# A change to a kernel

A Trainium2 kernel in Tile. Each change is traced through the code before it is run; then its result is given, and at the end why.

## The inputs

From the reference program:

~~~python
D_MODEL = 2048
BATCH = 1
SEQ = 256
DEPTH = 2
N_EVEN = (DEPTH + 1) // 2
N_ODD = DEPTH // 2
DN_ALPHA = (2.0 * DEPTH) ** 0.25
DN_BETA = (8.0 * DEPTH) ** -0.25
LN_EPS = 1e-5
CS_BLOCK = 128
POOL_WIDTH = D_MODEL // 2
POOL_WINDOWS = (2, 4, 8, 16)
POOL_GROUPS = len(POOL_WINDOWS)
POOL_GROUP_DIM = POOL_WIDTH // POOL_GROUPS
SB_HEADS = 8
SB_HEAD_DIM = (D_MODEL - POOL_WIDTH) // SB_HEADS
SB_WIDTH = SB_HEADS * SB_HEAD_DIM
SB_BLOCK = 128
EVEN_IN = POOL_WIDTH + 3 * SB_WIDTH
EVEN_MIX = POOL_WIDTH + SB_WIDTH
SGU_WIDTH = D_MODEL
SGU_GROUPS = 8
SGU_GROUP_DIM = SGU_WIDTH // SGU_GROUPS
SGU_CHUNK = 128
ODD_IN = 2 * SGU_WIDTH
FFN_DIM = 5632
N_EXPERTS = 8
TOP_K = 2
EXPERT_DIM = 1408
kernel_name = 'hybrid_pool_stickbreak_sgu_moe_deepnorm'
_first_inputs = setup_inputs
_narrow_inputs = setup_inputs
~~~

The reference program's inputs, by name, type and shape:

~~~text
x: float32 [1, 256, 2048]
even_w_in: float32 [1, 2048, 4096]
even_pool_w: float32 [1, 4, 256, 256]
even_pool_scale: float32 [1, 1024]
even_w_out: float32 [1, 2048, 2048]
even_ln1_g: float32 [1, 2048]
even_ln1_b: float32 [1, 2048]
even_ffn_w_gu: float32 [1, 2048, 11264]
even_ffn_w_down: float32 [1, 5632, 2048]
even_ln2_g: float32 [1, 2048]
even_ln2_b: float32 [1, 2048]
odd_w_in: float32 [1, 2048, 4096]
odd_sgu_ln_g: float32 [1, 2048]
odd_sgu_ln_b: float32 [1, 2048]
odd_sgu_w: float32 [1, 8, 128, 128]
odd_sgu_b: float32 [1, 8, 128]
odd_w_out: float32 [1, 2048, 2048]
odd_ln1_g: float32 [1, 2048]
odd_ln1_b: float32 [1, 2048]
odd_router: float32 [1, 2048, 8]
odd_moe_w_gu: float32 [1, 8, 2048, 2816]
odd_moe_w_down: float32 [1, 8, 1408, 2048]
odd_ln2_g: float32 [1, 2048]
odd_ln2_b: float32 [1, 2048]
~~~

## The kernel

This version passes the check below.

~~~python
import math
from contextlib import ExitStack
import numpy as np
import concourse.bass as bass
import concourse.tile as tile
from concourse import mybir
F32 = mybir.dt.float32
F32R = mybir.dt.float32r
BF16 = mybir.dt.bfloat16
I32 = mybir.dt.int32
AF = mybir.ActivationFunctionType
ALU = mybir.AluOpType
AX = mybir.AxisListType
P = 128
D = 2048
KC = D // P
NT = 2
CB = 512
NCB = D // CB
WINDOWS = (2, 4, 8, 16)
NEXP = 8
FF_BLOCKS = 5632 // CB
EXP_W = (512, 512, 384)
EXP_KC = 1408 // P
ALPHA = 4.0 ** 0.25
EPS = 1e-5
RSQRT_MAGIC = float(0x5F3759DF)
C_IDENT = 0
C_LT = 128
C_ONE = 256
C_IOTA1 = 384
C_IOTA8 = 512
C_MAIN = 520
C_NSUF = C_MAIN
C_NONE = C_NSUF + 128
C_NEG = C_NONE + 128
C_BAND = C_NEG + 128
C_ALL = C_BAND + 4 * 384
def make_consts():
    c = np.zeros((P, C_ALL), np.float32)
    i = np.arange(P)
    c[:, C_IDENT:C_IDENT + P] = np.eye(P)
    c[:, C_NSUF:C_NSUF + P] = np.where(i[:, None] >= i[None, :], -1.0, 0.0)
    c[:, C_NONE:C_NONE + P] = -1.0
    c[:, C_NEG:C_NEG + P] = np.where(i[:, None] >= i[None, :], -1e30, 0.0)
    c[:, C_LT:C_LT + P] = i[:, None] < i[None, :]
    c[:, C_ONE:C_ONE + P] = 1.0
    c[:, C_IOTA1:C_IOTA1 + P] = i[None, :] + 1
    c[:, C_IOTA8:C_IOTA8 + NEXP] = np.arange(NEXP)[None, :] - NEXP
    pos = np.arange(2 * P)
    for g, w in enumerate(WINDOWS):
        cnt = np.minimum(pos + 1, w).astype(np.float32)
        s, t = pos[:, None], pos[None, :]
        m = np.where((s <= t) & (s > t - w), np.float32(1.0) / cnt[None, :], np.float32(0.0))
        m = (m - np.eye(2 * P, dtype=np.float32)).astype(np.float32)
        o = C_BAND + g * 384
        c[:, o:o + 256] = m[:P]
        c[:, o + 256:o + 384] = m[P:, P:]
    return c
class Trunk:
    def __init__(self, ctx, tc, i, out):
        self.ctx, self.tc, self.nc, self.i, self.out = ctx, tc, tc.nc, i, out
    def pool(self, name, bufs=1, side=None, space=None):
        kw = {} if space is None else {"space": space}
        return self.tc.tile_pool(name=name, bufs=bufs, side=side, **kw)
    def acc(self):
        return self.pacc.tile([P, CB], F32, tag="acc", name="acc")
    def ps(self):
        return self.pps.tile([P, CB], F32, tag="ps", name="ps")
    def unit(self, name, dt=F32R, shape=None):
        return self.punit.tile(shape or [P, 8, P], dt, tag="unit", name=name)
    def after(self, ins, fence):
        if fence is not None:
            self.tc.add_manual_dep(ins.ins, fence.ins.name, mybir.DependencyInfo(
                mybir.DependencyClass.NoSync, mybir.DependencyReason.DATA), reason="order")
    def load_raw(self, src, kc, w, parts=1, tiles=None):
        src = src.rearrange("p (k n) -> p k n", k=kc)
        if tiles is None:
            raw = self.praw.tile([P, kc, w], F32, tag="raw", name="raw")
            tiles = [raw[:, q:q + kc // parts, :] for q in range(0, kc, kc // parts)]
        step = kc // len(tiles)
        for q, r in enumerate(tiles):
            self.nc.sync.dma_start(r, src[:, q * step:(q + 1) * step, :])
        return tiles
    def split(self, tiles, kc, w):
        nc = self.nc
        fence = self.fences.pop(0) if self.fences else None
        wh = self.pw.tile([P, kc, w], F32R, tag="wh", name="wh")
        wl = self.pw.tile([P, kc, w], F32R, tag="wl", name="wl")
        step = kc // len(tiles)
        for q, raw in enumerate(tiles):
            qs = slice(q * step, (q + 1) * step)
            self.after(nc.scalar.copy(wh[:, qs, :], raw), fence)
            self.after(nc.vector.tensor_tensor(wl[:, qs, :], raw, wh[:, qs, :].bitcast(F32), ALU.subtract), fence)
        return wh, wl
    def load_split(self, src, kc, w, parts=1):
        return self.split(self.load_raw(src, kc, w, parts), kc, w)
    def mm3(self, acc, xh, xl, wh, wl, first, last):
        mm = self.nc.tensor.matmul
        mm(acc, xh, wh, start=first, stop=False)
        mm(acc, xh, wl, start=False, stop=False)
        mm(acc, xl, wh, start=False, stop=last)
    def blocks(self, groups, lhs, tiles, w=CB):
        accs = {t: self.acc() for t in tiles}
        n = sum(g[2] for g in groups)
        k0 = 0
        for wh, wl, kc in groups:
            for t in tiles:
                for j in range(kc):
                    k = k0 + j
                    xh, xl = lhs(k, t)
                    self.mm3(accs[t][:, :w], xh, xl, wh[:, j, :], wl[:, j, :], k == 0, k == n - 1)
            k0 += kc
        return accs
    def block(self, groups, lhs, t, w=CB):
        return self.blocks(groups, lhs, [t], w)[t]
    def split_evac(self, src, hi, lo):
        self.nc.scalar.copy(hi, src)
        return self.nc.vector.tensor_tensor(lo, src, hi.bitcast(F32), ALU.subtract)
    def transpose4(self, src, n=4):
        ps = self.ps()
        for j in range(n):
            self.nc.tensor.transpose(ps[:, j * P:(j + 1) * P], src[:, j * P:(j + 1) * P], self.ident)
        return ps
    def load_gb(self, g, b):
        res = []
        for v in (g, b):
            cols = []
            for half in range(2):
                r = self.unit("gb", F32, [P, 1024])
                self.nc.sync.dma_start(r, v[half * 1024:(half + 1) * 1024].partition_broadcast(P))
                cols += [r[:, :CB], r[:, CB:]]
            res.append(cols)
        return res
    def stats_tile(self):
        return self.psm.tile([P, NCB, 6], F32, tag="stats", name="stats", bufs=4)
    def rstd(self, stats):
        nc, s = self.nc, self.psm
        mv = s.tile([P, 2], F32, tag="mv", name="mv", bufs=4)
        nc.vector.bn_aggr(mv, stats)
        v = s.tile([P, 1], F32, tag="lnv", name="lnv", bufs=4)
        y = s.tile([P, 1], F32, tag="lny", name="lny", bufs=4)
        q = s.tile([P, 1], F32, tag="lnq", name="lnq", bufs=4)
        nc.vector.tensor_scalar(v, mv[:, 1:2], EPS, None, ALU.add)
        nc.vector.tensor_scalar(y.bitcast(I32), v.bitcast(I32), -0.5, RSQRT_MAGIC, ALU.mult, ALU.add)
        for _ in range(3):
            nc.vector.scalar_tensor_tensor(q, y, v, y, ALU.mult, ALU.mult)
            nc.vector.tensor_scalar(q, q, -0.5, 1.5, ALU.mult, ALU.add)
            self.last = nc.vector.tensor_tensor(y, y, q, ALU.mult)
        return mv[:, 0:1], y
    def nmr(self, mean, rstd):
        r = self.psm.tile([P, 1], F32, tag="nmr", name="nmr", bufs=4)
        self.nc.vector.scalar_tensor_tensor(r, mean, -1.0, rstd, ALU.mult, ALU.mult)
        return r
    def ln_apply(self, x, mean, rstd, G, B, out=None):
        v = self.nc.vector
        v.scalar_tensor_tensor(x, x, mean, G, ALU.subtract, ALU.mult)
        v.scalar_tensor_tensor(x if out is None else out, x, rstd, B, ALU.mult, ALU.add)
    def add_stats(self, t, n, acc, stats, first):
        nc = self.nc
        hs = self.h[t][:, n * CB:(n + 1) * CB]
        if first:
            nc.vector.scalar_tensor_tensor(hs, hs, ALPHA, acc, ALU.mult, ALU.add)
        else:
            nc.vector.tensor_tensor(hs, hs, acc, ALU.add)
        if stats is not None:
            nc.vector.bn_stats(stats[:, n, :], hs)
    def ln_to_lhs(self, t, stats, which, xT):
        nc = self.nc
        mean, rstd = self.rstd(stats)
        self.fences += [self.last] * (1 if t == 0 else 7)
        gc, bc = self.lncols[:, 2 * which, :], self.lncols[:, 2 * which + 1, :]
        for half in range(2):
            xh = self.unit("xh")
            xl = self.unit("xl")
            for q in range(2):
                n = half * 2 + q
                hs = self.h[t][:, n * CB:(n + 1) * CB]
                nc.vector.tensor_scalar(hs, hs, mean, rstd, ALU.subtract, ALU.mult)
                ps = self.transpose4(hs).rearrange("p (c t) -> p c t", c=4)
                f = self.pln.tile([P, 4, P], F32, tag="lnT", name="lnT")
                for j in range(4):
                    c = n * 4 + j
                    nc.scalar.activation(f[:, j, :], ps[:, j, :], AF.Identity, bias=bc[:, c:c + 1],
                                         scale=gc[:, c:c + 1])
                self.split_evac(f, xh[:, q * 4:q * 4 + 4, :], xl[:, q * 4:q * 4 + 4, :])
            xT[t, half] = (xh, xl)
    def finish_h(self, G, B):
        v = self.nc.vector
        def piece(t, n, fence):
            hs = self.h[t][:, n * CB:(n + 1) * CB]
            self.after(v.tensor_tensor(hs, hs, G[n], ALU.mult), fence)
            v.tensor_tensor(hs, hs, B[n], ALU.add)
        self.todo = [(t, n, piece) for n in range(NCB) for t in range(NT)]
    def flush(self, fence, k=2):
        for _ in range(min(k, len(self.todo))):
            t, n, piece = self.todo.pop(0)
            piece(t, n, fence)
    @staticmethod
    def lhs_of(xT):
        def lhs(k, t):
            xh, xl = xT[t, k // 8]
            return xh[:, k % 8, :], xl[:, k % 8, :]
        return lhs
    def even_mixer(self):
        nc, i = self.nc, self.i
        xT = {}
        first = []
        def load_x(t, half):
            xh, xl = self.unit("x0h"), self.unit("x0l")
            raw = self.praw.tile([P, 8, P], F32, tag="raw", name="xraw")
            nc.sync.dma_start(raw, i["xT"][t, half].rearrange("p (k n) -> p k n", k=8))
            for q in range(2):
                qs = slice(q * 4, q * 4 + 4)
                self.split_evac(raw[:, qs, :], xh[:, qs, :], xl[:, qs, :])
            xT[t, half] = (xh, xl)
        for kg in range(4):
            if kg % 2 == 0:
                load_x(0, kg // 2)
            first.append((*self.load_split(i["even_w_in"][0, kg], 4, CB, parts=2 if kg == 0 else 1), 4))
            if kg % 2 == 0:
                load_x(1, kg // 2)
        self.load_consts()
        lhs = self.lhs_of(xT)
        with self.pool("att", side="right") as pa:
            self.pa = pa
            self.ca = pa.tile([P, C_ALL - C_MAIN], F32, tag="ca", name="ca", bufs=1)
            self.band = self.ca[:, C_BAND - C_MAIN:]
            self.nsuf = self.ca[:, 0:P]
            self.none = self.ca[:, P:2 * P]
            self.poolw = pa.tile([P, 4, 2, 256], F32, tag="poolw", name="poolw", bufs=1)
            self.pscale = pa.tile([P, 8], F32, tag="pscale", name="pscale", bufs=1)
            self.negm = pa.tile([P, P], BF16, tag="negm", name="negm", bufs=1)
            self.identb = pa.tile([P, P], BF16, tag="identb", name="identb", bufs=1)
            self.mixA = None
            self.mixP = None
            v = {}
            qk = {}
            for n in range(8):
                groups = first if n == 0 else [
                    (*self.load_split(i["even_w_in"][n, kg], 4, CB), 4) for kg in range(4)]
                if n == 2:
                    nc.sync.dma_start(self.ca, i["consts"][:, C_MAIN:C_ALL])
                    nc.vector.tensor_copy(self.negm, self.ca[:, 2 * P:3 * P])
                    nc.vector.tensor_copy(self.identb, self.ident)
                    nc.sync.dma_start(self.poolw, i["even_pool_w"].rearrange("p (g c d) -> p g c d", g=4, c=2))
                    nc.sync.dma_start(self.pscale, i["even_pool_scale"])
                if n == 0:
                    for t in range(NT):
                        v[t] = self.unit("v", F32, [P, 1024])
                if 2 <= n < 6:
                    qk[n] = self.unit("qkT", F32, [P, 4, 2 * P])
                if n == 6:
                    self.p = {}
                both = self.blocks(groups, lhs, range(NT)) if n == 0 else None
                for t in range(NT):
                    acc = both[t] if n == 0 else self.block(groups, lhs, t)
                    if n < 2:
                        nc.scalar.copy(v[t][:, n * CB:(n + 1) * CB], acc)
                    elif n < 6:
                        tok = pa.tile([P, CB], F32, tag="tok", name="tok", bufs=2)
                        nc.scalar.mul(tok, acc, 1.0 / math.sqrt(P) if n % 2 == 0 else 1.0)
                        ps = self.transpose4(tok).rearrange("p (c t) -> p c t", c=4)
                        nc.vector.tensor_copy(qk[n][:, :, t * P:(t + 1) * P], ps)
                    else:
                        p = pa.tile([P, CB], F32, tag="p", name="p", bufs=3)
                        nc.scalar.copy(p, acc)
                        self.p[t] = p
                        self.pool_mixer(n - 6, t)
                if n in (3, 5):
                    self.attention((n - 3) // 2, qk[n - 1], qk[n], v)
        mixA, mixP = self.mixA, self.mixP
        def mlhs(k, t):
            m = mixA if k < 8 else mixP
            return m[t][0][:, k % 8, :], m[t][1][:, k % 8, :]
        return mlhs
    def attention(self, half, qT, kT, v):
        nc, pa = self.nc, self.pa
        if self.mixA is None:
            self.mixA = {t: (self.unit("mAh"), self.unit("mAl")) for t in range(NT)}
        W = 3 * P
        for hl in range(4):
            head = half * 4 + hl
            Z = self.ps()
            mm = nc.tensor.matmul
            mm(Z[:, 0:256], kT[:, hl, 0:P], qT[:, hl, :], start=True, stop=False, skip_group_check=True)
            mm(Z[:, 256:W], kT[:, hl, P:], qT[:, hl, P:], start=False, stop=False, skip_group_check=True)
            mm(Z[:, 0:P], self.identb, self.negm, start=False, stop=False, skip_group_check=True)
            mm(Z[:, 256:W], self.identb, self.negm, start=False, stop=False, skip_group_check=True)
            L = pa.tile([P, W], F32, tag="attL", name="attL", bufs=2)
            nc.scalar.activation(L, Z[:, :W], AF.Abs)
            nc.scalar.activation(L, L, AF.Exp, scale=-1.0)
            nc.scalar.activation(L, L, AF.Ln, bias=1.0)
            nc.vector.scalar_tensor_tensor(L, Z[:, :W], 0.0, L, ALU.max, ALU.add)
            mm(Z[:, :W], self.nsuf, L, start=False, stop=False, skip_group_check=True)
            mm(Z[:, P:256], self.none, L[:, 256:W], start=False, stop=True, skip_group_check=True)
            a = pa.tile([P, W], F32, tag="atta", name="atta", bufs=2)
            nc.scalar.activation(a, Z[:, :W], AF.Exp)
            O = self.ps()
            hs = slice(head * P, (head + 1) * P)
            mm(O[:, 0:256], v[0][:, hs], a[:, 0:256], start=True, stop=False, skip_group_check=True)
            mm(O[:, P:256], v[1][:, hs], a[:, 256:W], start=False, stop=True, skip_group_check=True)
            for t in range(NT):
                hi, lo = self.mixA[t]
                self.split_evac(O[:, t * P:(t + 1) * P], hi[:, head, :], lo[:, head, :])
    def pool_mixer(self, n, t):
        nc, pa = self.nc, self.pa
        mm = nc.tensor.matmul
        if self.mixP is None:
            self.mixP = {}
        if t not in self.mixP:
            self.mixP[t] = (self.unit("mPh"), self.unit("mPl"))
        hi, lo = self.mixP[t]
        for gl in range(2):
            g = n * 2 + gl
            bo = g * 384
            ps = self.ps()
            for c in range(2):
                cs = slice(gl * 256 + c * P, gl * 256 + (c + 1) * P)
                o = ps[:, c * P:(c + 1) * P]
                if t == 0:
                    mm(o, self.p[0][:, cs], self.band[:, bo:bo + P], start=c == 0, stop=True, skip_group_check=True)
                else:
                    mm(o, self.p[0][:, cs], self.band[:, bo + P:bo + 256], start=c == 0, stop=False,
                       skip_group_check=True)
                    mm(o, self.p[1][:, cs], self.band[:, bo + 256:bo + 384], start=False, stop=True,
                       skip_group_check=True)
            dT = pa.tile([P, 2, P], F32, tag="dT", name="dT", bufs=2)
            nc.scalar.copy(dT, ps[:, 0:256].rearrange("p (c t) -> p c t", c=2))
            y = self.ps()
            for d in range(2):
                for c in range(2):
                    mm(y[:, d * P:(d + 1) * P], self.poolw[:, g, c, d * P:(d + 1) * P], dT[:, c, :],
                       start=d == 0 and c == 0, stop=c == 1, skip_group_check=True)
            for d in range(2):
                ch = g * 2 + d
                sc = self.pscale[:, ch:ch + 1]
                ys = y[:, d * P:(d + 1) * P]
                nc.scalar.mul(hi[:, ch, :], ys, sc)
                nc.vector.scalar_tensor_tensor(lo[:, ch, :], ys, sc, hi[:, ch, :].bitcast(F32),
                                               ALU.mult, ALU.subtract)
    def out_proj(self, w, lhs, g, b, router=None):
        stats = [self.stats_tile() for _ in range(NT)]
        for n in range(NCB):
            groups = [(*self.load_split(w[n, kg], 4, CB), 4) for kg in range(4)]
            if n == NCB - 1:
                G, B = self.load_gb(g, b)
                if router is not None:
                    self.load_ahead()
            for t in range(NT):
                acc = self.block(groups, lhs, t)
                self.add_stats(t, n, acc, stats[t], True)
                if router is not None:
                    if n > 0:
                        router(t, n - 1)
                    if n == NCB - 1:
                        router(t, n)
        return stats, G, B
    def ffn(self, xT, G, B):
        nc, i = self.nc, self.i
        lhs = self.lhs_of(xT)
        stats = [self.stats_tile() for _ in range(NT)]
        with self.pool("ffn", side="right") as pf:
            def gate_up(j):
                accs = {}
                hT = {}
                for u in range(2):
                    groups = [(*self.load_split(i["even_ffn_gu"][j, u, kg], 4, CB), 4) for kg in range(4)]
                    for t in range(NT):
                        accs[u, t] = self.block(groups, lhs, t)
                        if j == 1 or (j == 0 and u == 1):
                            self.flush(self.lo_ins)
                        if u == 1:
                            hT[t] = self.swiglu(pf, accs[0, t], accs[1, t], CB, 4, "f")
                return hT
            def down(j, hT, last):
                groups = [(*self.load_split(i["even_ffn_down"][j, n], 4, CB), 4) for n in range(NCB)]
                order = [(t, n) for t in range(NT) for n in range(NCB)] if last else \
                        [(t, n) for n in range(NCB) for t in range(NT)]
                G = B = None
                if last:
                    G, B = self.load_gb(i["even_ln2_g"], i["even_ln2_b"])
                for t, n in order:
                    acc = self.block([groups[n]], lambda k, t: (hT[t][0][:, k, :], hT[t][1][:, k, :]), t)
                    self.add_stats(t, n, acc, stats[t] if last else None, j == 0)
                return G, B
            prev = None
            self.finish_h(G, B)
            self.lo_ins = None
            for j in range(FF_BLOCKS):
                hT = gate_up(j)
                if prev is not None:
                    down(j - 1, prev, False)
                prev = hT
            G, B = down(FF_BLOCKS - 1, prev, True)
        return stats, G, B
    def swiglu(self, pf, gate, up, w, nch, tag):
        nc = self.nc
        s = self.pln.tile([P, CB], F32, tag="lnT", name="silu")
        nc.scalar.activation(s[:, :w], gate[:, :w], AF.Silu)
        nc.vector.tensor_tensor(s[:, :w], s[:, :w], up[:, :w], ALU.mult)
        ps = self.transpose4(s, nch)
        hi = pf.tile([P, 4, P], F32R, tag="hTh", name="hTh", bufs=4)
        lo = pf.tile([P, 4, P], F32R, tag="hTl", name="hTl", bufs=4)
        pv = ps[:, :w].rearrange("p (c t) -> p c t", c=nch)
        self.lo_ins = self.split_evac(pv, hi[:, :nch, :], lo[:, :nch, :])
        return hi, lo
    def sgu(self, xT, G0, B0):
        nc, i = self.nc, self.i
        lhs = self.lhs_of(xT)
        mix = {}
        with self.pool("sgu", side="right") as pg:
            wT = pg.tile([P, 8, P], F32, tag="sguw", name="sguw", bufs=1)
            bB = pg.tile([P, 8, P], F32, tag="sgub", name="sgub", bufs=1)
            v = {(t, hf): pg.tile([P, 1024], F32, tag="sguv", name="sguv", bufs=4)
                 for t in range(NT) for hf in range(2)}
            mT = {}
            self.finish_h(G0, B0)
            stats = [self.stats_tile() for _ in range(NT)]
            G = B = None
            for n in range(8):
                groups = [(*self.load_split(i["odd_w_in"][n, kg], 4, CB), 4) for kg in range(4)]
                if n == 1:
                    nc.sync.dma_start(wT, i["odd_sgu_w"].rearrange("p (g t) -> p g t", g=8))
                    nc.sync.dma_start(bB.rearrange("p g t -> p (g t)"), i["odd_sgu_b"].partition_broadcast(P))
                    nc.gpsimd.affine_select(wT, wT, pattern=[[0, 8], [1, P]], compare_op=ALU.is_ge, fill=0.0,
                                            base=0, channel_multiplier=-1)
                if n == 3:
                    G, B = self.load_gb(i["odd_sgu_ln_g"], i["odd_sgu_ln_b"])
                for t in range(NT):
                    acc = self.block(groups, lhs, t)
                    if n < 4:
                        vs = v[t, n // 2][:, (n % 2) * CB:(n % 2 + 1) * CB]
                        nc.scalar.activation(vs, acc, AF.Gelu_apprx_tanh)
                        bs = nc.vector.bn_stats(stats[t][:, n, :], vs)
                        if n in (1, 2):
                            self.flush(bs)
                        if n == 3:
                            mean, rstd = self.rstd(stats[t])
                            for q in range(4):
                                vs = v[t, q // 2][:, (q % 2) * CB:(q % 2 + 1) * CB]
                                self.ln_apply(vs, mean, rstd, G[q], B[q])
                                ps = self.ps()
                                for j in range(4):
                                    c = q * 4 + j
                                    nc.tensor.matmul(ps[:, j * P:(j + 1) * P],
                                                     v[t, q // 2][:, (c % 8) * P:(c % 8 + 1) * P],
                                                     wT[:, c // 2, :], start=True, stop=True)
                                if q % 2 == 0:
                                    mT[t, q // 2] = self.unit("mT", F32)
                                nc.vector.tensor_tensor(
                                    mT[t, q // 2][:, (q % 2) * 4:(q % 2) * 4 + 4, :].rearrange(
                                        "p (g c) t -> p g c t", c=2),
                                    ps.rearrange("p (g c t) -> p g c t", g=2, c=2),
                                    bB[:, q * 2:q * 2 + 2, :].unsqueeze(2).to_broadcast([P, 2, 2, P]),
                                    ALU.add)
                    else:
                        q = n - 4
                        u = pg.tile([P, CB], F32, tag="sguu", name="sguu", bufs=2)
                        nc.scalar.activation(u, acc, AF.Gelu_apprx_tanh)
                        ps = self.transpose4(u).rearrange("p (c t) -> p c t", c=4)
                        m = self.pln.tile([P, 4, P], F32, tag="lnT", name="sgum")
                        cs = slice((q % 2) * 4, (q % 2) * 4 + 4)
                        nc.vector.tensor_tensor(m, ps, mT[t, q // 2][:, cs, :], ALU.mult)
                        if q % 2 == 0:
                            mix[t, q // 2] = (self.unit("mxh"), self.unit("mxl"))
                        hi, lo = mix[t, q // 2]
                        self.split_evac(m, hi[:, cs, :], lo[:, cs, :])
        return self.lhs_of(mix)
    def router_prep(self, pm):
        nc, i = self.nc, self.i
        self.gR = pm.tile([P, KC, NEXP], F32, tag="gR", name="gR", bufs=1)
        bR = pm.tile([P, KC, NEXP], F32, tag="bR", name="bR", bufs=1)
        cols = pm.tile([P, 2, KC], F32, tag="rcols", name="rcols", bufs=1)
        red = pm.tile([P, 2 * NEXP], F32, tag="rred", name="rred", bufs=1)
        self.rows = pm.tile([P, 2 * NEXP], F32, tag="rrows", name="rrows", bufs=1)
        nc.sync.dma_start(bR, i["odd_router"].rearrange("p (k e) -> p k e", k=KC))
        nc.sync.dma_start(cols, i["ln_cols"][:, 4 * KC:].rearrange("p (a c) -> p a c", a=2))
        for a, dst in ((0, self.gR), (1, bR)):
            nc.vector.tensor_tensor(dst, bR, cols[:, a, :].unsqueeze(2).to_broadcast([P, KC, NEXP]), ALU.mult)
            nc.vector.tensor_reduce(red[:, a * NEXP:(a + 1) * NEXP], dst.rearrange("p k e -> p e k"), AX.X, ALU.add)
        ps = self.ps()
        nc.tensor.matmul(ps[:, :2 * NEXP], self.c[:, C_ONE:C_ONE + P], red, start=True, stop=True)
        nc.vector.tensor_copy(self.rows, ps[:, :2 * NEXP])
        self.lg = self.acc()
    def router_step(self, t, n):
        nc = self.nc
        ps = self.transpose4(self.h[t][:, n * CB:(n + 1) * CB])
        rT = self.pln.tile([P, CB], F32, tag="lnT", name="rT")
        nc.scalar.copy(rT, ps)
        for j in range(4):
            k = n * 4 + j
            nc.tensor.matmul(self.lg[:, t * NEXP:(t + 1) * NEXP], rT[:, j * P:(j + 1) * P], self.gR[:, k, :],
                             start=k == 0 and t == 0, stop=k == KC - 1, skip_group_check=True)
    def load_ahead(self):
        self.ahead = []
        for u in range(2):
            for kg in range(4):
                n = u * 4 + kg
                tiles = None
                if 4 <= n < 7:
                    tiles = [self.unit("ahead", F32, [P, 2, CB]) for _ in range(2)]
                elif n == 7:
                    tiles = [self.pm.tile([P, 4, P], F32, tag="hTh", name="ahead", bufs=4).rearrange(
                        "p a b -> p (a b)").unsqueeze(1) for _ in range(4)]
                self.ahead.append(self.load_raw(self.i["odd_moe_gu"][0, u, kg], 4, CB, tiles=tiles))
        tiles = [self.pm.tile([P, 4, P], F32, tag="hTl", name="ahead", bufs=4).rearrange(
            "p a b -> p (a b)").unsqueeze(1) for _ in range(4)]
        self.ahead.append(self.load_raw(self.i["odd_moe_gu"][0, 2, 0], 4, CB, tiles=tiles))
    def moe(self, pm, stats, G, B):
        nc, tc, i = self.nc, self.tc, self.i
        xtok = {}
        sel, pos1, gg = {}, {}, {}
        mm = nc.tensor.matmul
        for t in range(NT):
            gg[t] = pm.tile([P, 2 * P], F32R, tag="gg", name="gg", bufs=2)
            nc.vector.tensor_copy(gg[t][:, :P], self.ident)
            nc.gpsimd.memset(gg[t][:, P:].bitcast(F32), 0.0)
        for t in range(NT):
            mean, rstd = self.rstd(stats[t])
            if t == 0:
                self.fences += [self.last]
            nmr = self.nmr(mean, rstd)
            lrow = pm.tile([P, NEXP], F32, tag="lrow", name="lrow", bufs=2)
            logits = pm.tile([P, NEXP], F32, tag="logits", name="logits", bufs=2)
            nc.vector.scalar_tensor_tensor(lrow, self.rows[:, :NEXP], nmr, self.rows[:, NEXP:],
                                           ALU.mult, ALU.add)
            nc.vector.scalar_tensor_tensor(logits, self.lg[:, t * NEXP:(t + 1) * NEXP], rstd, lrow,
                                           ALU.mult, ALU.add)
            sel[t], gates = self.top2(logits)
            if t == 1:
                self.fences += [self.last] * 3
            gv = gg[t][:, P:P + 2 * NEXP].rearrange("p (e s) -> p e s", s=2)
            nc.scalar.copy(gv[:, :, 0], gates)
            nc.vector.tensor_tensor(gv[:, :, 1], gates, gv[:, :, 0].bitcast(F32), ALU.subtract)
            pp = self.ps()
            mm(pp[:, :NEXP], self.c[:, C_LT:C_LT + P], sel[t], start=True, stop=t == 0)
            if t == 1:
                mm(pp[:, :NEXP], self.c[:, C_ONE:C_ONE + P], sel[0], start=False, stop=True)
            pos1[t] = pm.tile([P, NEXP], F32, tag="pos1", name="pos1", bufs=2)
            nc.vector.scalar_tensor_tensor(pos1[t], pp[:, :NEXP], 1.0, sel[t], ALU.add, ALU.mult)
            for half in range(2):
                xtok[t, half] = (self.unit("xth", shape=[P, 1024]), self.unit("xtl", shape=[P, 1024]))
            for n in range(NCB):
                hs = self.h[t][:, n * CB:(n + 1) * CB]
                if t:
                    nc.scalar.activation(hs, hs, AF.Identity, bias=nmr, scale=rstd)
                    nc.vector.tensor_tensor(hs, hs, G[n], ALU.mult)
                    nc.vector.tensor_tensor(hs, hs, B[n], ALU.add)
                else:
                    self.ln_apply(hs, mean, rstd, G[n], B[n])
                xh, xl = xtok[t, n // 2]
                cs = slice((n % 2) * CB, (n % 2 + 1) * CB)
                nc.scalar.copy(xh[:, cs], hs)
                nc.gpsimd.tensor_tensor(xl[:, cs], hs, xh[:, cs].bitcast(F32), ALU.subtract)
        cnt = self.ps()
        mm(cnt[:, :NEXP], self.c[:, C_ONE:C_ONE + P], sel[0], start=True, stop=False)
        mm(cnt[:, :NEXP], self.c[:, C_ONE:C_ONE + P], sel[1], start=False, stop=True)
        most = pm.tile([P, 1], I32, tag="most", name="most", bufs=1)
        nc.vector.tensor_reduce(most, cnt[:, :NEXP], AX.X, ALU.max)
        fstats = [self.stats_tile() for _ in range(NT)]
        gat = self.gather(xtok, [pos1[t][:, 0:2] for t in range(NT)], gg, 0, 0)
        for q in range(4):
            gat[3](q)
        for e in range(NEXP):
            cur = gat
            hT = self.expert_up(e, cur, e % 2)
            step = None
            if e % 2 and e + 1 < NEXP:
                gat = self.gather(xtok, [pos1[t][:, e + 1:e + 3] for t in range(NT)], gg, e + 1, 0)
                step = gat[3]
            self.expert_down(e, cur, e % 2, hT, e == 0, fstats if e == NEXP - 1 else None, step)
        G, B = self.load_gb(i["odd_ln2_g"], i["odd_ln2_b"])
        most_v = nc.values_load(most[0:1, 0:1], min_val=0, max_val=2 * P)
        with tc.If(most_v > P):
            pr = pm.tile([P, NT, NEXP], F32, tag="pr", name="pr", bufs=1)
            for t in range(NT):
                nc.vector.tensor_copy(pr[:, t, :], pos1[t])
            with tc.For_i(0, NEXP) as e:
                gat = self.gather(xtok, [pr[:, t, 0:1] for t in range(NT)], gg, 0, P, num=1)
                for q in range(4):
                    gat[3](q)
                hT = self.expert_up(e, gat, 0)
                self.expert_down(e, gat, 0, hT, False, None)
                sh = pm.tile([P, NT, 3 * NEXP], F32, tag="sh", name="sh", bufs=1)
                for t in range(NT):
                    gv = gg[t][:, P:P + 2 * NEXP]
                    nc.vector.tensor_copy(sh[:, t, :NEXP], pr[:, t, :])
                    nc.vector.tensor_copy(sh[:, t, NEXP:], gv.bitcast(F32))
                    nc.vector.tensor_copy(pr[:, t, 0:NEXP - 1], sh[:, t, 1:NEXP])
                    nc.vector.tensor_copy(gv[:, 0:2 * NEXP - 2], sh[:, t, NEXP + 2:3 * NEXP])
            for t in range(NT):
                for n in range(NCB):
                    nc.vector.bn_stats(fstats[t][:, n, :], self.h[t][:, n * CB:(n + 1) * CB])
        k = 0
        for t in range(NT):
            mean, rstd = self.rstd(fstats[t])
            nmr = self.nmr(mean, rstd)
            for n in range(NCB):
                hs = self.h[t][:, n * CB:(n + 1) * CB]
                if k % 3 == 2:
                    self.ln_apply(hs, mean, rstd, G[n], B[n])
                else:
                    nc.scalar.activation(hs, hs, AF.Identity, bias=nmr, scale=rstd)
                    nc.vector.tensor_tensor(hs, hs, G[n], ALU.mult)
                    nc.gpsimd.tensor_tensor(hs, hs, B[n], ALU.add)
                nc.sync.dma_start(self.out[t * P:(t + 1) * P, n * CB:(n + 1) * CB], hs)
                k += 1
    def top2(self, logits):
        nc, s = self.nc, self.pm
        vec = nc.vector
        def small(tag, w=NEXP):
            return s.tile([P, w], F32, tag=tag, name=tag, bufs=2)
        m8 = small("m8")
        vec.max(m8, logits)
        eq = small("eq")
        i8 = self.c[:, C_IOTA8:C_IOTA8 + NEXP]
        idx = small("idx", 1)
        ohs = []
        for r in range(2):
            if r == 0:
                vec.tensor_scalar(eq, logits, m8[:, 0:1], None, ALU.is_equal)
            else:
                vec.scalar_tensor_tensor(eq, logits, m8[:, 1:2], ohs[0], ALU.is_equal, ALU.is_gt)
            vec.tensor_tensor(eq, eq, i8, ALU.mult)
            vec.tensor_reduce(idx, eq, AX.X, ALU.min)
            oh = small(f"oh{r}")
            vec.tensor_scalar(oh, i8, idx, None, ALU.is_equal)
            ohs.append(oh)
        ex = small("ex", 1)
        w1 = small("w1", 1)
        w2 = small("w2", 1)
        vec.tensor_tensor(ex, m8[:, 1:2], m8[:, 0:1], ALU.subtract)
        nc.scalar.activation(ex, ex, AF.Exp)
        vec.tensor_scalar(w1, ex, 1.0, None, ALU.add)
        vec.reciprocal(w1, w1)
        vec.tensor_tensor(w2, ex, w1, ALU.mult)
        sel = small("sel")
        gates = small("gates")
        self.last = vec.tensor_tensor(sel, ohs[0], ohs[1], ALU.add)
        vec.tensor_scalar(gates, ohs[0], w1, None, ALU.mult)
        vec.scalar_tensor_tensor(gates, ohs[1], w2, gates, ALU.mult, ALU.add)
        return sel, gates
    def gather(self, xtok, pos, gg, e, offset, num=2):
        nc, pm = self.nc, self.pm
        mm = nc.tensor.matmul
        Dt = []
        for t in range(NT):
            d = pm.tile([P, 2, P], F32R, tag="Dt", name="Dt", bufs=2)[:, :num, :]
            for p in range(num):
                if offset:
                    nc.vector.tensor_scalar(d[:, p, :], self.iota1, float(offset), pos[t][:, p:p + 1],
                                            ALU.add, ALU.is_equal)
                else:
                    nc.vector.tensor_scalar(d[:, p, :], self.iota1, pos[t][:, p:p + 1], None, ALU.is_equal)
            Dt.append(d)
        xe = {}
        us = {}
        def quarter(q):
            for part in range(2):
                if q % (3 - num) == 0:
                    us[part] = self.unit("xe", shape=[P, (3 - num) * 4, num * P])
                u = us[part][:, q % (3 - num) * 4:q % (3 - num) * 4 + 4, :]
                for r in range(2):
                    ps = self.ps()
                    for j in range(2):
                        o = ps[:, j * num * P:(j + 1) * num * P]
                        c = q * 4 + r * 2 + j
                        cs = slice((c % 8) * P, (c % 8 + 1) * P)
                        for t in range(NT):
                            mm(o, xtok[t, c // 8][part][:, cs], Dt[t].rearrange("p a b -> p (a b)"),
                               start=j == 0 and t == 0, stop=t == 1, skip_group_check=True)
                    nc.scalar.copy(u[:, r * 2:r * 2 + 2, :],
                                   ps[:, :2 * num * P].rearrange("p (c t) -> p c t", c=2))
                xe[q, part] = u
        DTs, gss = [], []
        for p in range(num):
            ps = self.ps()
            for t in range(NT):
                mm(ps[:, t * 256:(t + 1) * 256], Dt[t][:, p, :], gg[t], start=t == 0, stop=True,
                   skip_group_check=True)
            DT = pm.tile([P, NT, P], F32R, tag="DT", name="DT", bufs=3)
            pv = ps.rearrange("p (a b) -> p a b", a=2)
            nc.scalar.copy(DT, pv[:, :, 0:P])
            gs = pm.tile([P, 1], F32, tag="gs", name="gs", bufs=4)
            nc.vector.tensor_reduce(gs, pv[:, :, P + 2 * (e + p):P + 2 * (e + p) + 2], AX.XY, ALU.add)
            DTs.append(DT)
            gss.append(gs)
        return xe, DTs, gss, quarter
    def expert_up(self, e, gat, p):
        i, pm = self.i, self.pm
        xe = gat[0]
        def lhs(k, t):
            ts = slice(p * P, (p + 1) * P)
            return xe[k // 4, 0][:, k % 4, ts], xe[k // 4, 1][:, k % 4, ts]
        hT = []
        for b, w in enumerate(EXP_W):
            accs = []
            for u in range(2):
                groups = []
                for kg in range(4):
                    if b < 2:
                        src = i["odd_moe_gu"][e, b * 2 + u, kg]
                    else:
                        src = i["odd_moe_gu2"][e, u, kg]
                    raw = self.ahead.pop(0) if self.ahead else self.load_raw(src, 4, w)
                    groups.append((*self.split(raw, 4, w), 4))
                accs.append(self.block(groups, lhs, 0, w))
            hT.append(self.swiglu(pm, accs[0], accs[1], w, w // P, "m"))
        return hT
    def expert_down(self, e, gat, p, hT, first, stats, step=None):
        nc, i, pm = self.nc, self.i, self.pm
        DT, gs = gat[1][p], gat[2][p]
        def lhs(k, t):
            return hT[k // 4][0][:, k % 4, :], hT[k // 4][1][:, k % 4, :]
        for n in range(NCB):
            if step is not None:
                step(n)
            groups = []
            for kg, kc in enumerate((4, 4, 3)):
                o = kg * 4 * CB * P
                src = i["odd_moe_down"][e, n][o:o + kc * CB * P].rearrange("(p m) -> p m", p=P)
                groups.append((*self.load_split(src, kc, CB), kc))
            acc = self.block(groups, lhs, 0)
            yh = pm.tile([P, CB], F32R, tag="yh", name="yh", bufs=2)
            yl = pm.tile([P, CB], F32R, tag="yl", name="yl", bufs=1)
            nc.scalar.mul(yh, acc, gs)
            nc.vector.scalar_tensor_tensor(yl, acc, gs, yh.bitcast(F32), ALU.mult, ALU.subtract)
            for t in range(NT):
                ps = self.ps()
                nc.tensor.matmul(ps, DT[:, t, :], yh, start=True, stop=False)
                nc.tensor.matmul(ps, DT[:, t, :], yl, start=False, stop=True)
                self.add_stats(t, n, ps, None if stats is None else stats[t], first)
    def load_consts(self):
        nc, i = self.nc, self.i
        nc.sync.dma_start(self.c, i["consts"][:, 0:C_MAIN])
        nc.sync.dma_start(self.lncols, i["ln_cols"][:, :4 * KC].rearrange("p (a c) -> p a c", a=4))
    def build(self):
        nc, ctx, i = self.nc, self.ctx, self.i
        e = ctx.enter_context
        pc = e(self.pool("const"))
        self.psm = e(self.pool("small"))
        self.pln = e(self.pool("ln", 2))
        self.praw = e(self.pool("raw", 4))
        self.pw = e(self.pool("w", 4))
        self.punit = e(self.pool("units", 18))
        self.pacc = e(self.pool("acc", 4, space=bass.MemoryType.PSUM))
        self.pps = e(self.pool("ps", 4, space=bass.MemoryType.PSUM))
        self.c = pc.tile([P, C_MAIN], F32, tag="c", name="c")
        self.fences = []
        self.lncols = pc.tile([P, 4, KC], F32, tag="lncols", name="lncols")
        self.ident = self.c[:, C_IDENT:C_IDENT + P]
        self.iota1 = self.c[:, C_IOTA1:C_IOTA1 + P]
        nc.scalar.preload_act_table_set("natural_log_exp_and_others")
        mlhs = self.even_mixer()
        ph = e(self.pool("h", side="right"))
        self.h = [ph.tile([P, D], F32, tag=f"h{t}", name=f"h{t}") for t in range(NT)]
        for t in range(NT):
            nc.sync.dma_start(self.h[t], i["x"][t * P:(t + 1) * P, :])
        stats, G, B = self.out_proj(i["even_w_out"], mlhs, i["even_ln1_g"], i["even_ln1_b"])
        xT = {}
        for t in range(NT):
            self.ln_to_lhs(t, stats[t], 0, xT)
        stats, G, B = self.ffn(xT, G, B)
        xT = {}
        for t in range(NT):
            self.ln_to_lhs(t, stats[t], 1, xT)
        mlhs = self.sgu(xT, G, B)
        pm = e(self.pool("moe", side="right"))
        self.pm = pm
        self.router_prep(pm)
        stats, G, B = self.out_proj(i["odd_w_out"], mlhs, i["odd_ln1_g"], i["odd_ln1_b"], self.router_step)
        self.moe(pm, stats, G, B)
def trunk_kernel(tc, i, out):
    with ExitStack() as ctx:
        Trunk(ctx, tc, i, out).build()
def pack_cols(w, cols, kgroups, width):
    kc = w.shape[0] // (P * kgroups)
    v = np.stack([w[:, c:c + width] for c in cols])
    v = v.reshape(len(cols), kgroups, kc, P, width)
    return np.ascontiguousarray(v.transpose(0, 1, 3, 2, 4)).reshape(len(cols), kgroups, P, kc * width)
def layouts(x, even_w_in, even_pool_w, even_pool_scale, even_w_out, even_ln1_g, even_ln1_b,
            even_ffn_w_gu, even_ffn_w_down, even_ln2_g, even_ln2_b,
            odd_w_in, odd_sgu_ln_g, odd_sgu_ln_b, odd_sgu_w, odd_sgu_b, odd_w_out,
            odd_ln1_g, odd_ln1_b, odd_router, odd_moe_w_gu, odd_moe_w_down,
            odd_ln2_g, odd_ln2_b):
    a = {}
    x2 = np.ascontiguousarray(x[0])
    a["x"] = x2
    a["xT"] = np.ascontiguousarray(
        x2.reshape(NT, P, 2, 8, P).transpose(0, 2, 4, 3, 1)).reshape(NT, 2, P, 8 * P)
    a["consts"] = make_consts()
    cols = [3072, 3584, 1024, 2048, 1536, 2560, 0, 512]
    a["even_w_in"] = pack_cols(even_w_in[0], cols, 4, CB)
    a["even_pool_w"] = np.ascontiguousarray(
        even_pool_w[0].reshape(4, 2, P, 256).transpose(2, 0, 1, 3)).reshape(P, 4 * 2 * 256)
    a["even_pool_scale"] = np.ascontiguousarray(even_pool_scale[0].reshape(8, P).T)
    wo = pack_cols(even_w_out[0], range(0, D, CB), 4, CB)
    a["even_w_out"] = np.ascontiguousarray(wo[:, [2, 3, 0, 1]])
    for n, v in (("even_ln1_g", even_ln1_g), ("even_ln1_b", even_ln1_b), ("even_ln2_g", even_ln2_g),
                 ("even_ln2_b", even_ln2_b), ("odd_ln1_g", odd_ln1_g), ("odd_ln1_b", odd_ln1_b),
                 ("odd_ln2_g", odd_ln2_g), ("odd_ln2_b", odd_ln2_b),
                 ("odd_sgu_ln_g", odd_sgu_ln_g), ("odd_sgu_ln_b", odd_sgu_ln_b)):
        a[n] = np.ascontiguousarray(v[0])
    ff = FF_BLOCKS * CB
    cols = [c for j in range(FF_BLOCKS) for c in (j * CB, ff + j * CB)]
    a["even_ffn_gu"] = pack_cols(even_ffn_w_gu[0], cols, 4, CB).reshape(FF_BLOCKS, 2, 4, P, 4 * CB)
    wd = even_ffn_w_down[0].reshape(FF_BLOCKS, 4, P, NCB, CB)
    a["even_ffn_down"] = np.ascontiguousarray(wd.transpose(0, 3, 2, 1, 4)).reshape(FF_BLOCKS, NCB, P, 4 * CB)
    a["odd_w_in"] = pack_cols(odd_w_in[0], [2048, 2560, 3072, 3584, 0, 512, 1024, 1536], 4, CB)
    a["ln_cols"] = np.ascontiguousarray(np.stack(
        [v[0].reshape(KC, P).T for v in (even_ln1_g, even_ln1_b, even_ln2_g, even_ln2_b, odd_ln1_g, odd_ln1_b)],
        axis=1)).reshape(P, 6 * KC)
    a["odd_sgu_w"] = np.ascontiguousarray(odd_sgu_w[0].transpose(2, 0, 1)).reshape(P, 8 * P)
    a["odd_sgu_b"] = np.ascontiguousarray(odd_sgu_b[0].reshape(8 * P))
    a["odd_w_out"] = pack_cols(odd_w_out[0], range(0, D, CB), 4, CB)
    a["odd_router"] = np.ascontiguousarray(
        odd_router[0].reshape(KC, P, NEXP).transpose(1, 0, 2)).reshape(P, KC * NEXP)
    ed = EXP_KC * P
    gu = odd_moe_w_gu[0]
    a["odd_moe_gu"] = np.stack([pack_cols(gu[x], [0, ed, CB, ed + CB], 4, CB) for x in range(NEXP)])
    a["odd_moe_gu2"] = np.stack([pack_cols(gu[x], [2 * CB, ed + 2 * CB], 4, EXP_W[2]) for x in range(NEXP)])
    wd = odd_moe_w_down[0].reshape(NEXP, EXP_KC, P, NCB, CB)
    a["odd_moe_down"] = np.concatenate(
        [np.ascontiguousarray(wd[:, k:k + kc].transpose(0, 3, 2, 1, 4)).reshape(NEXP, NCB, P * kc * CB)
         for k, kc in ((0, 4), (4, 4), (8, 3))], axis=2)
    return a
def build_nc(shapes):
    import concourse.bacc as bacc
    nc = bacc.Bacc("TRN2", target_bir_lowering=False, num_devices=1, dynamic_dma_scratch_size=1024)
    i = {n: nc.dram_tensor(f"in_{n}_dram", s, F32, kind="ExternalInput").ap() for n, s in shapes.items()}
    out = nc.dram_tensor("out_0_dram", (NT * P, D), F32, kind="ExternalOutput").ap()
    with tile.TileContext(nc) as tc:
        trunk_kernel(tc, i, out)
    return nc
def kernel(**inputs):
    from concourse.bass_utils import run_bass_kernel_spmd as run
    a = layouts(**{n: np.asarray(v) for n, v in inputs.items()})
    nc = build_nc({n: v.shape for n, v in a.items()})
    r = run(nc, [{f"in_{n}_dram": v for n, v in a.items()}], core_ids=[0])
    return r.results[0]["out_0_dram"].reshape(1, NT * P, D)
~~~

## The check

Each version is built for the chip and then run in the instruction-level simulator with its race detector on. The run must end, and the outputs must be finite and agree with the reference within bounds. A version can fail by a data race, a semaphore race, a deadlock, NaN or inf, wrong values, a read of memory that it has not written, or a refusal by the build. The simulator fills memory that was never written with NaN and refuses most reads of bytes that still belong to an earlier tile. Tile gives a tile its slot at its first write; tiles of one tag take their slots in the order in which the code first writes them, while other ready work may be reordered; a deadlock over slots is found when the kernel is built.

## Change 1, to the kernel above

~~~diff
--- before.py
+++ after.py
@@ -741,8 +741,8 @@
         pc = e(self.pool("const"))
         self.psm = e(self.pool("small"))
         self.pln = e(self.pool("ln", 2))
-        self.praw = e(self.pool("raw", 4))
-        self.pw = e(self.pool("w", 4))
+        self.praw = e(self.pool("raw", 6))
+        self.pw = e(self.pool("w", 3))
         self.punit = e(self.pool("units", 18))
         self.pacc = e(self.pool("acc", 4, space=bass.MemoryType.PSUM))
         self.pps = e(self.pool("ps", 4, space=bass.MemoryType.PSUM))
~~~

### Trace

1. The diff has one hunk, in `build`.
   - `self.praw = e(self.pool("raw", 6))`: tag `raw` goes from 4 slots to 6.
   - `self.pw = e(self.pool("w", 3))`: tags `wh` and `wl` go from 4 slots to 3 each.
   - No shape, index, operand, PSUM pool or hand-made dependency changes.

2. Space. One `raw`, `wh` or `wl` slot is at most 4 x 512 x 4 = 8192 bytes per partition. Before: 4 + 4 + 4 = 12 slots, 98304 bytes. After: 6 + 3 + 3 = 12 slots, 98304 bytes. The sum does not move, so the allocation total closes.

3. Does the deeper `raw` pool break anything? Each raw tile is written by `dma_start(r, src...)` and read by the scalar copy and vector subtract in `split`, or by `split_evac` in `load_x`. In `load_ahead`, n = 0 to 3 pass `tiles=None` and hold four raw slots, while the others use `unit`, `hTh` or `hTl`. Four held out of six leaves more room than before. This closes.

4. Does a four-group list survive three `wh` slots where one block consumes it? In `expert_up`, `self.block(groups, lhs, 0, w)` reads group 0 for j = 0 to 3 and never returns to it. Slot 0 frees, group 3 is split into it, and the block finishes. `expert_down` loads only three groups. Both close.

5. Where two token tiles share the list, as in `out_proj`, `gate_up`, `sgu` and `even_mixer` with n > 0, group 0 is read by block t=0 and again by block t=1. Group 3's `wh` needs group 0's slot, so t=1 must read group 0 before t=0 reads group 3. The `acc` order is t=0, then t=1. The t=0 tile is first written with group 0 at k=0, so t=1's tile may then be first written with group 0 too. Its matmuls are ready and can move ahead of t=0's group 3. In `gate_up` at u=1, accs (0,0), (0,1), (1,0) and (1,1) need exactly four slots, which exist. In the odd `out_proj`, `self.lg` holds one, leaving three for two. No cycle is forced here, only reordering. For n=0, `blocks` runs t inside each group, which is easier still.

6. `down` with `last` False: the order is (0,0), (1,0), (0,1), (1,1) and so on, written (t,n). Each group serves two adjacent blocks. Group 0 is done after two blocks and frees its slot for group 3. This closes.

7. `down(FF_BLOCKS - 1, prev, True)`: `order = [(t, n) for t in range(NT) for n in range(NCB)] if last`. The blocks run (0,0), (0,1), (0,2), (0,3), (1,0), (1,1), (1,2), (1,3), each with `[groups[n]]` alone. The list `groups = [... for n in range(NCB)]` splits four pairs first.
   - Slots: groups[0], [1] and [2] take the three `wh` slots (and the three `wl` slots). groups[3] must wait for one of them.
   - groups[0] is read by (0,0) and (1,0), groups[1] by (0,1) and (1,1), groups[2] by (0,2) and (1,2). A release depends on all accessors, so none frees until a t=1 block has run.

8. Can (1,0) be pulled ahead, as in step 5? Each block calls `self.acc()` and first writes it with `start=first`. All these tiles carry tag `acc`, and tiles of one tag are first written in code order. (1,0)'s acc therefore comes after (0,3)'s acc. The first write of (0,3)'s acc is the matmul at k=0 that reads `groups[3]`'s `wh`. Unlike step 5, the earlier accumulator cannot be opened without the missing group.
   - Cycle: the split of groups[3] waits for the release of groups[0], [1] or [2]. That release waits for block (1,0), (1,1) or (1,2). Those wait for the first write of (0,3)'s acc, which waits for the split of groups[3].
   - Could freeing `acc` slots help? `add_stats` drains (0,0) to (0,2), so slots are free, but the order remains. With four `w` slots groups[3] fits at once and the cycle is absent.

9. Could earlier holders leave a spare slot? The pool has three in all, and groups[0] to [2] precede groups[3] in the tag and are all still live. The extra `raw` slots let groups[3]'s DMA land but provide no `wh` slot.

10. Remaining places: the fences in `ln_to_lhs` and `moe` tie splits to `rstd` or `top2` results, whose producers do not need those splits. The `For_i` body uses single-block lists. Neither adds a fault.

11. Ranking: the two-tile blocks of step 5 only need reordering. The last `down` is a slot cycle on every schedule, met when the build schedules the end of the FFN and before any simulated run. The forecast is a deadlock over the `wh`/`wl` slots, found at build.

Verdict before the run: it deadlocks (chance of passing: 4 in 100).

### Result

The version deadlocked.

~~~text
DeadlockException: Deadlock detected!
Tile wh_6501 (needed by I-6503, InstTensorCopy from kernel.py::93) is waiting for a slot of tag 'wh' (without tag= or offset=, a tile's tag is its name) of pool 'w' (bufs=3); all of that tag's slots are held by wh_6483, wh_6489, wh_6495.
Tile raw_6921 (needed by I-6922, InstDMACopy from kernel.py::83) is waiting for a slot of tag 'raw' (without tag= or offset=, a tile's tag is its name) of pool 'raw' (bufs=6); all of that tag's slots are held by raw_6499, raw_6789, raw_6795, raw_6801, raw_6807, raw_6915.
If the tiles on a line above must be live at the same time, raise bufs= for their tag or give some of them another tag.
  line 839, in kernel: nc = build_nc({n: v.shape for n, v in a.items()})
  line 833, in build_nc: with tile.TileContext(nc) as tc:
~~~

## Trying a fix

Steps 7 and 8 found this. `wh_6483`, `wh_6489` and `wh_6495` fit `groups[0]` to `groups[2]` of the last `down`, and `wh_6501` fits `groups[3]`, still holding its source `raw_6499`. `raw_6921` waits in `sgu`, downstream. A repair must release one group before block (0,3).

~~~diff
--- before.py
+++ after.py
@@ -376,5 +376,5 @@
             def down(j, hT, last):
                 groups = [(*self.load_split(i["even_ffn_down"][j, n], 4, CB), 4) for n in range(NCB)]
-                order = [(t, n) for t in range(NT) for n in range(NCB)] if last else \
+                order = [(t, 0) for t in range(NT)] + [(t, n) for t in range(NT) for n in range(1, NCB)] if last else \
                         [(t, n) for n in range(NCB) for t in range(NT)]
                 G = B = None
~~~

Blocks (0,0) and (1,0) now come first, so `groups[0]` releases its `wh` and `wl` slots for `groups[3]`; groups 1 to 3 then fill exactly three slots. All eight blocks and their statistics remain, and no space total changes. The remaining risk is a hidden deadlock after the FFN, chiefly in the odd `out_proj`, where `self.lg` leaves three `acc` slots; its two token blocks need only two, so success is likely. Chance of passing: 89 in 100.

The patched version passed the check.

The run confirms that reading `groups[0]` in (0,0) and (1,0) first lets the list fit three slots. The patch cures the fault for the check (not run on a chip) and keeps both pool sizes. It gives up the strict token order: (1,0) now precedes (0,1). "A repair must release one group" is too strict: with `self.pool("w", 4)` all four pairs fit, as they do in the version before the change, which has four `raw` slots. Beside six `raw` slots it would not fit the memory. The 14 slots of 8192 bytes, `units` (73728), `h` (16384), `ln` (4096), `hTh` and `hTl` (16384), and `yh` and `yl` (6144) alone come to 231424 bytes per partition. The Trainium skill's page "SBUF — State Buffer" gives 224 KiB, 229376 bytes. The printed code shows no other place to mend.

## Why change 1 failed

The deciding rule is the one the check states: tiles of one tag are first written in the order in which the code writes them. It holds the `acc` tile of (1,0) behind that of (0,3), though no data passes between the two blocks. Before the change, `self.pool("w", 4)` protected these lines, since all four pairs fitted at once.

On a chip. The build stops while the instructions are being ordered, so no program exists and nothing reaches a chip.

The trace in hindsight. Steps 7 and 8 decided it and hold. The space recount agrees: 12 slots of 8192 bytes, 98304 bytes, before and after; `load_ahead` holds four `raw` tiles, and `expert_down` splits three groups. The patched version also settles step 5 for the build: `even_mixer`, both `out_proj` calls, `gate_up` and `sgu` get through with three slots, the odd `out_proj` even while `self.lg` holds one `acc` slot. The single-block lists of the experts were ordered too. Whether the simulated run entered `tc.If(most_v > P)` is not shown.

To carry over. When a change lowers `bufs` of a tag, find every list of its tiles built before its readers and check the reading order: if each tile is read again only for accumulators that are first written after one of their tag whose first write needs the last tile, the whole list must fit in the slots.
